# A change to a kernel

A Trainium2 kernel in Tile. Each change is traced through the code before it is run; then its result is given, and at the end why.

## The inputs

From the reference program:

~~~python
D_MODEL = 1024
BATCH = 1
SEQ = 1024
DEPTH = 1
CHUNK = 64
LEFT_CHUNKS = 8
BAND = (LEFT_CHUNKS + 1) * CHUNK
Q_BLOCK = 128
EPS = 1e-6
NEG = -1e30
A_HEADS = 8
A_HEAD_DIM = 64
A_WIDTH = A_HEADS * A_HEAD_DIM
REL_CLIP = 128
B_HEADS = 4
B_HEAD_DIM = 64
B_V_DIM = 2 * B_HEAD_DIM
B_QK_WIDTH = B_HEADS * 2 * B_HEAD_DIM
B_WIDTH = B_HEADS * B_V_DIM
T5_BUCKETS = 32
T5_MAX_DIST = 128
N_BRANCH = 2
D_FF = 2816
MIX_IN = 3 * A_WIDTH + 2 * B_QK_WIDTH + B_WIDTH + N_BRANCH * D_MODEL
SPLITS = list(np.cumsum([A_WIDTH, A_WIDTH, A_WIDTH, B_QK_WIDTH, B_QK_WIDTH, B_WIDTH]).tolist())
kernel_name = "hybrid_chunk_band_diff_attn_gated_macaron"
_drawn_inputs = setup_inputs
def setup_inputs(seed: int = 0) -> dict:
    key = jax.random.key(seed)
    ks = jax.random.split(key, 24)
    def dense(k, shape, fan_in):
        return jax.random.normal(k, shape, jnp.float32) * (fan_in ** -0.5)
    def gain(k, shape):
        return 1.0 + 0.05 * jax.random.normal(k, shape, jnp.float32)
    L = DEPTH
    return {
        "x": jax.random.normal(ks[0], (BATCH, SEQ, D_MODEL), jnp.float32),
        "ffn1_norm": gain(ks[1], (L, D_MODEL)),
        "ffn1_w_in": dense(ks[2], (L, D_MODEL, 2 * D_FF), D_MODEL),
        "ffn1_w_out": dense(ks[3], (L, D_FF, D_MODEL), D_FF),
        "mix_norm": gain(ks[4], (L, D_MODEL)),
        "w_mix_in": dense(ks[5], (L, D_MODEL, MIX_IN), D_MODEL),
        "b_gate": 0.02 * jax.random.normal(ks[6], (L, N_BRANCH * D_MODEL), jnp.float32),
        "rel_bias_a": 0.1 * jax.random.normal(ks[7], (L, A_HEADS, 2 * REL_CLIP + 1), jnp.float32),
        "lambda_q1": 0.1 * jax.random.normal(ks[8], (L, B_HEAD_DIM), jnp.float32),
        "lambda_k1": 0.1 * jax.random.normal(ks[9], (L, B_HEAD_DIM), jnp.float32),
        "lambda_q2": 0.1 * jax.random.normal(ks[10], (L, B_HEAD_DIM), jnp.float32),
        "lambda_k2": 0.1 * jax.random.normal(ks[11], (L, B_HEAD_DIM), jnp.float32),
        "subln_g": gain(ks[12], (L, B_V_DIM)),
        "t5_bias": 0.1 * jax.random.normal(ks[13], (B_HEADS, T5_BUCKETS), jnp.float32),
        "w_branch_a": dense(ks[14], (L, A_WIDTH, D_MODEL), A_WIDTH),
        "w_branch_b": dense(ks[15], (L, B_WIDTH, D_MODEL), B_WIDTH),
        "w_o": dense(ks[16], (L, D_MODEL, D_MODEL), D_MODEL),
        "ffn2_norm": gain(ks[17], (L, D_MODEL)),
        "ffn2_w_in": dense(ks[18], (L, D_MODEL, 2 * D_FF), D_MODEL),
        "ffn2_w_out": dense(ks[19], (L, D_FF, D_MODEL), D_FF),
        "final_norm": gain(ks[20], (D_MODEL,)),
    }
def setup_inputs(seed=0):
    import zlib
    import numpy as np
    out = dict(_drawn_inputs(seed))
    spreads = {}
    factors = {'b_gate': 8.0,
     'rel_bias_a': 8.0,
     'lambda_k1': 8.0,
     'lambda_q2': 8.0,
     'subln_g': 3.158,
     't5_bias': 2.675,
     'ffn2_norm': 3.146}
    for name, (base, spread) in spreads.items():
        noise = np.random.default_rng([zlib.crc32(name.encode()), seed]).standard_normal(out[name].shape)
        drawn = base * np.exp(spread * noise) if base else spread * noise
        out[name] = __import__('jax').numpy.asarray(drawn.astype(out[name].dtype))
    for name, factor in factors.items():
        out[name] = (out[name] * factor).astype(out[name].dtype)
    return out
~~~

## The kernel

This version passes the check below. Parts that the changes do not touch are left out, as marked.

~~~python
import math
from contextlib import ExitStack
import concourse.bass as bass
import concourse.tile as tile
from concourse import mybir
from concourse.masks import make_identity
from concourse._compat import with_exitstack
F32 = mybir.dt.float32
F32R = mybir.dt.float32r
AF = mybir.ActivationFunctionType
ALU = mybir.AluOpType
PSUM = bass.MemoryType.PSUM
DRAM = bass.MemoryType.DRAM
P = 128
S = 1024
D = 1024
NT = S // P
KT = D // P
HALF = 512
FF = 2816
NF = FF // P
A_HEADS, A_DIM = 8, 64
B_HEADS, B_DIM = 4, 64
REL_CLIP = 128
EPS = 1e-6
BIG = 1e30
LAMBDA_INIT = 0.8 - 0.6 * math.exp(0.0)
QA, KA, VA, QB, KB, VB, GATE = 0, 512, 1024, 1536, 2048, 2560, 3072
# ... lines 29 to 35 left out
]
RAW, WU, TF, TT = 6, 20, 8, 3
SPARE = ("T3", "N4", "B22")
SPARE1 = ()
FST = 1
RATE = (.5, .5, .5, .5)
WA = 640
EA = 768
WB = 1024
EB = 1152
@with_exitstack
def hybrid_layer_kernel(ctx, tc, x, ffn1_norm, ffn1_w_in, ffn1_w_out, mix_norm, w_mix_in,
                        b_gate, rel_bias_a, lambda_q1, lambda_k1, lambda_q2, lambda_k2,
                        subln_g, t5_bias, w_branch_a, w_branch_b, w_o, ffn2_norm,
                        ffn2_w_in, ffn2_w_out, final_norm, out):
    nc = tc.nc
    x, out = x[0], out[0]
    w_mix = w_mix_in[0]
    const = ctx.enter_context(tc.tile_pool(name="const", bufs=1))
    small = ctx.enter_context(tc.tile_pool(name="small", bufs=4))
    sb = ctx.enter_context(tc.tile_pool(name="sb", bufs=1))
    dram = ctx.enter_context(tc.tile_pool(name="dram", bufs=1, space=DRAM))
    def big(shape, name, dtype=F32R):
        return sb.tile(shape, dtype, tag="big", bufs=14, name=name)
    def raw_tile(shape, name="raw", dtype=F32):
        return sb.tile(shape, dtype, tag="raw", bufs=RAW, name=name)
    def unit(shape, name="unit"):
        return sb.tile(shape, F32R, tag="w", bufs=WU, name=name)
    def temp(shape, name="temp"):
        return sb.tile(shape, F32, tag="f", bufs=TF, name=name)
    def wtemp(shape, name, dtype=F32):
        return sb.tile(shape, dtype, tag="t", bufs=TT, name=name)
    def branch_unit(shape, name):
        return wtemp(shape, name, F32R)
    ident = const.tile([P, P], F32, name="ident")
    make_identity(nc, ident)
    junk = const.tile([P, HALF], mybir.dt.bfloat16, name="junk")
    neg_half = const.tile([P, 1], F32, name="neg_half")
    nc.vector.memset(neg_half, -0.5)
    def split(src, hi, lo, scale=None, on_pool=False):
        if scale is None:
            nc.scalar.copy(out=hi, in_=src)
        else:
            nc.scalar.activation(out=hi, in_=src, func=AF.Copy, scale=scale)
        h = hi.bitcast(F32)
        if scale is None:
            (nc.gpsimd if on_pool else nc.vector).tensor_tensor(out=lo, in0=src, in1=h, op=ALU.subtract)
        else:
            nc.vector.scalar_tensor_tensor(out=lo, in0=src, scalar=scale, in1=h,
                                           op0=ALU.mult, op1=ALU.subtract)
    def split_units(src, make=unit, on_pool=False):
        hi, lo = (make(list(src.shape), n) for n in ("whi", "wlo"))
        split(src, hi, lo, on_pool=on_pool)
        return hi, lo
    def add(out_, a, b, op=ALU.add):
        nc.vector.tensor_tensor(out=out_, in0=a, in1=b, op=op)
    def w_cols(w, c0, n, k0=0, nk=KT):
        return w.rearrange("(k p) f -> p k f", p=P)[:, k0:k0 + nk, c0:c0 + n]
    def load(src, tile_):
        nc.sync.dma_start(out=tile_, in_=src)
        return tile_
    def move(eng, dst, src):
        eng.dma_start(out=dst.bitcast(F32), in_=src.bitcast(F32))
    def mm3(ps, a, b, first, last):
        nc.tensor.matmul(ps, a[0], b[0], start=first, stop=False)
        nc.tensor.matmul(ps, a[0], b[1], start=False, stop=False)
        nc.tensor.matmul(ps, a[1], b[0], start=False, stop=last)
    def load_gain(g):
        t = sb.tile([P, D], F32, tag="gain", bufs=1, name="gain")
        nc.scalar.dma_start(out=t, in_=g.partition_broadcast(P))
        return t
    def rsqrt(v):
        r = small.tile([P, 1], F32, tag="r", name="r")
        nc.gpsimd.tensor_tensor(out=r, in0=v, in1=neg_half, op=ALU.pow)
        return r
    def rstd_row(xt):
        ssq = small.tile([P, 2], F32, tag="ssq", name="ssq")
        for d in range(2):
            nc.scalar.activation(out=junk, in_=xt[:, d * HALF:(d + 1) * HALF], func=AF.Square,
                                 scale=D ** -0.5, accum_out=ssq[:, d:d + 1])
        v = small.tile([P, 1], F32, tag="v", name="v")
        nc.vector.scalar_tensor_tensor(out=v, in0=ssq[:, 0:1], scalar=EPS, in1=ssq[:, 1:2],
                                       op0=ALU.add, op1=ALU.add)
        return rsqrt(v)
    PRODUCTS = (("A11", "B11"), ("A12", "B21"), ("S1", "T1"), ("S2", "T2"),
                ("S3", "T3"), ("S4", "B22"), ("A22", "N4"))
    U_OPS = tuple(a for a, _ in PRODUCTS)
    def new_u():
        return {n: tuple(big([P, 4, HALF], f"{n}{c}") for c in "hl") for n in U_OPS}
    def norm_pair(pr, xt, gain, u, ps):
        diag = []
        for h in range(2):
            r = rstd_row(xt[h])
            dg = small.tile([P, P], F32, tag="dg", bufs=3, name="dg")
            nc.vector.tensor_scalar(out=dg, in0=ident, scalar1=r, scalar2=None, op0=ALU.mult)
            diag.append(dg)
            for d in range(2):
                c = slice(d * HALF, (d + 1) * HALF)
                nc.gpsimd.tensor_tensor(out=xt[h][:, c], in0=xt[h][:, c], in1=gain[:, c], op=ALU.mult)
        c = slice(pr * P, (pr + 1) * P)
        def block(h, d):
            tr = ps.tile([P, 4, P], F32, tag="tr", bufs=2, name="tr")
            for k in range(4):
                nc.tensor.matmul(tr[:, k, :], xt[h][:, d * HALF + k * P:d * HALF + (k + 1) * P], diag[h],
                                 start=True, stop=True)
            return tr
        def put(name, src, on_pool=False):
            hi, lo = u[name]
            split(src, hi[:, :, c], lo[:, :, c], on_pool=on_pool)
        a21 = temp([P, 4, P], "a21")
        nc.scalar.copy(out=a21, in_=block(1, 0))
        a22 = block(1, 1)
        s1 = temp([P, 4, P], "s1")
        add(s1, a22, a21)
        put("A22", a22)
        a11 = block(0, 0)
        put("A11", a11)
        s2, s3, s4 = (temp([P, 4, P], f"s{n}") for n in (2, 3, 4))
        add(s2, s1, a11, ALU.subtract)
        add(s3, a11, a21, ALU.subtract)
        a12 = block(0, 1)
        put("A12", a12)
        add(s4, a12, s2, ALU.subtract)
        for n, s in (("S1", s1), ("S2", s2), ("S4", s4), ("S3", s3)):
            put(n, s, n in ("S4", "S3"))
    def weight_ops(blocks, shape, on_pool=()):
        t = {}
        def diff(name, a, b):
            t[name] = wtemp(shape, name)
            add(t[name], a, b, ALU.subtract)
            return t[name]
        def get(name):
            if name == "T1":
                diff("T1", blocks["B12"], blocks["B11"])
            elif name == "T2":
                diff("T2", blocks["B22"], t["T1"])
            elif name == "T3":
                diff("T3", blocks["B22"], blocks["B12"])
            elif name == "N4":
                diff("N4", blocks["B21"], t["T2"])
            return split_units(t[name] if name in t else blocks[name], on_pool=name in on_pool)
        return get
    class Combine:
        def __init__(self, ps, shape, sink):
            self.ps, self.shape, self.sink, self.held = ps, shape, sink, {}
        def acc(self):
            n = math.prod(self.shape[1:])
            full = self.ps.tile([P, HALF], F32, tag="mm", bufs=6, name="prod")[:, :n]
            return full if len(self.shape) == 2 else full.rearrange("p (a b) -> p a b", a=self.shape[1])
        def after(self, m, p):
            h = self.held
            if m == 0:
                h["u"] = temp(self.shape, "u")
                nc.scalar.copy(out=h["u"], in_=p)
            elif m == 1:
                c11 = temp(self.shape, "c11")
                add(c11, p, h["u"])
                self.sink(0, 0, c11)
            elif m == 2:
                h["p5"] = p
            elif m == 3:
                add(h["u"], p, h["u"])
                h["c12"] = temp(self.shape, "c12")
                add(h["c12"], h["p5"], h["u"])
            elif m == 4:
                add(h["u"], p, h["u"])
                c22 = temp(self.shape, "c22")
                add(c22, h["p5"], h["u"])
                self.sink(1, 1, c22)
            elif m == 5:
                add(h["c12"], p, h["c12"])
                self.sink(0, 1, h["c12"])
            else:
                add(h["u"], p, h["u"])
                self.sink(1, 0, h["u"])
    def weights(w, c1, c2, on_pool=()):
        r1, r2 = (load(w_cols(w, c, P), raw_tile([P, KT, P])) for c in (c1, c2))
        return weight_ops({"B11": r1[:, :4], "B21": r1[:, 4:], "B12": r2[:, :4], "B22": r2[:, 4:]},
                          [P, 4, P], on_pool)
    def weights_now(*args):
        get = weights(*args)
        return {bn: get(bn) for _, bn in PRODUCTS}.get
    def strassen_t(get, u, ps, make_sink, pieces=1):
        n = HALF // pieces
        ops = {}
        for piece in range(pieces):
            c = slice(piece * n, (piece + 1) * n)
            ch = Combine(ps, [P, n], make_sink(piece * n, n))
            for m, (an, bn) in enumerate(PRODUCTS):
                if piece == 0:
                    ops[bn] = get(bn)
                acc = ch.acc()
                for k in range(4):
                    mm3(acc, [v[:, k, :] for v in ops[bn]], [v[:, k, c] for v in u[an]], k == 0, k == 3)
                ch.after(m, acc)
    def ffn_in(w_in, first, u, ps, h_d, extra=None):
        silu = []
        for j in range(NF):
            if j == 4 and extra:
                with tc.issue_after(silu[-1].ins):
                    extra(ps)
            def make_sink(c0, n, j=j):
                keep = {}
                def sink(th, blk, ap):
                    if blk == 0:
                        silu.append(nc.scalar.activation(out=ap, in_=ap, func=AF.Silu))
                    keep[th, blk] = ap
                    if (th, 0) in keep and (th, 1) in keep:
                        h = keep[th, 1]
                        nc.vector.tensor_tensor(out=h, in0=h, in1=keep[th, 0], op=ALU.mult)
                        nc.sync.dma_start(out=h_d[j][:, th * HALF + c0:th * HALF + c0 + n], in_=h)
                return sink
            strassen_t(first if j == 0 else weights(w_in, j * P, FF + j * P), u, ps, make_sink, 2 if j == 0 else 1)
    def ffn_out(w_out, h_d, x_src, x_part, ps, finish):
        xu = [big([P, 2, D], "x", F32) for _ in range(NT // 2)]
        xs = [xu[t // 2][:, t % 2, :] for t in range(NT)]
        for t in range(NT):
            nc.scalar.dma_start(out=xs[t], in_=x_src[t])
        groups = [range(j, j + 2) for j in range(0, NF, 2)]
        for g, js in enumerate(groups):
            last = g == len(groups) - 1
            hs, ws = [], []
            for j in js:
                hr = load(h_d[j], raw_tile([P, S]))
                wr = load(w_out[j * P:(j + 1) * P, :], raw_tile([P, D]))
                hs.append([split_units(hr[:, c * HALF:(c + 1) * HALF]) for c in range(2)])
                ws.append([split_units(wr[:, c * HALF:(c + 1) * HALF]) for c in range(2)])
            for t in ([4, 0, 5, 1, 6, 2, 7, 3] if last else range(NT)):
                xt = xs[t]
                if last and x_part:
                    xt = load(x_part[t], raw_tile([P, D], "xt"))
                tc_ = slice((t % 4) * P, (t % 4 + 1) * P)
                for dh in range(2):
                    c = slice(dh * HALF, (dh + 1) * HALF)
                    po = ps.tile([P, HALF], F32, tag="mm", bufs=6, name="po")
                    for n in range(len(js)):
                        mm3(po, [v[:, tc_] for v in hs[n][t // 4]], ws[n][dh], n == 0, n == len(js) - 1)
                    nc.vector.scalar_tensor_tensor(out=xt[:, c], in0=po, scalar=0.5, in1=xt[:, c],
                                                   op0=ALU.mult, op1=ALU.add)
                if last:
                    finish(t, xt)
                elif x_part and g == len(groups) - 2:
                    nc.sync.dma_start(out=x_part[t], in_=xt)
    def drams(n, shape, name, dtype=F32):
        return [dram.tile(shape, dtype, name=f"{name}{i}") for i in range(n)]
    h_d = drams(NF, [P, S], "h")
    x_part = drams(NT, [P, D], "xp")
    x_mid = drams(NT, [P, D], "xm")
# ... lines 284 to 287 left out
    g_d = drams(2 * KT, [P, S], "g")
    ta_d = drams(KT, [P, S], "ta")
    diag_a = dram.tile([A_HEADS, P, EA], F32, name="diag_a")
    diag_b = dram.tile([B_HEADS, P, EB], F32, name="diag_b")
    rows = lambda a: [a[t * P:(t + 1) * P, :] for t in range(NT)]
    gsub = const.tile([P, 1], F32, name="gsub")
    bg = const.tile([P, 16], F32, name="bg")
    neg_lam = const.tile([P, 1], F32, name="neg_lam")
    lams = []
    def skewed(diag, h, length, p0, p1, c0, c1):
        return bass.AP(diag.tensor, diag.offset + h * P * length + P - 1 + p0 * (length - 1) + c0,
                       [[length - 1, p1 - p0], [1, c1 - c0]])
    def setup(ps):
        def stage(shape, name):
            return sb.tile(shape, F32, tag="gain", bufs=1, name=name)
# ... lines 303 to 308 left out
        tb = small.tile([B_HEADS, 32], F32, tag="tb", bufs=1, name="tb")
# ... lines 310 to 320 left out
        far = small.tile([64, 64], F32, tag="far", bufs=1, name="far")
# ... lines 322 to 327 left out
        for q, k in ((lambda_q1, lambda_k1), (lambda_q2, lambda_k2)):
            qk = []
            for v in (q, k):
                vt = small.tile([P, B_DIM], F32, tag="lv", bufs=2, name="lv")
                nc.scalar.dma_start(out=vt, in_=v[0].partition_broadcast(P))
                qk.append(vt)
            dot = small.tile([P, 1], F32, tag="dot", name="dot")
            nc.vector.tensor_tensor_reduce(out=qk[0], in0=qk[0], in1=qk[1], scale=1.0, scalar=0.0,
                                           op0=ALU.mult, op1=ALU.add, accum_out=dot)
            lams.append(dot)
        nc.scalar.dma_start(out=gsub, in_=subln_g[0].rearrange("(p o) -> p o", o=1))
        nc.vector.tensor_scalar(out=gsub, in0=gsub, scalar1=1.0 - LAMBDA_INIT, scalar2=None, op0=ALU.mult)
        bg_rows = stage([16, P], "bg_rows")
        nc.scalar.dma_start(out=bg_rows, in_=b_gate[0].rearrange("(j p) -> j p", p=P))
        trb = ps.tile([P, 4, P], F32, tag="tr", bufs=2, name="trb")
        nc.tensor.transpose(trb[:, 0, :16], bg_rows, ident[:16, :16])
        nc.vector.tensor_copy(out=bg, in_=trb[:, 0, :16])
    with tc.tile_pool(name="ps1", bufs=1, space=PSUM) as ps:
        u = new_u()
        for pr in range(4):
            xt = [raw_tile([P, D], "xt") for _ in range(2)]
            for h in range(2):
                load(rows(x)[pr + 4 * h], xt[h])
            if pr == 0:
                gain = load_gain(ffn1_norm[0])
            if pr == FST:
                first = weights_now(ffn1_w_in[0], 0, FF, SPARE1)
            norm_pair(pr, xt, gain, u, ps)
        ffn_in(ffn1_w_in[0], first, u, ps, h_d, setup)
        gain = load_gain(mix_norm[0])
        u2 = {}
        pair = {}
        def finish1(t, xt):
            if not u2:
                u2.update(new_u())
            nc.sync.dma_start(out=x_mid[t], in_=xt)
            pair[t // 4] = xt
            if t < 4:
                norm_pair(t, [pair[0], pair[1]], gain, u2, ps)
        ffn_out(ffn1_w_out[0], h_d, rows(x), x_part, ps, finish1)
        def project_v(br, c0):
            rw = [load(w_cols(w_mix, c0, HALF, 2 * r, 2), raw_tile([P, 2, HALF])) for r in range(4)]
            gets = [weight_ops({"B11": rw[q][:, :, :256], "B12": rw[q][:, :, 256:],
                                "B21": rw[2 + q][:, :, :256], "B22": rw[2 + q][:, :, 256:]},
                               [P, 2, 256]) for q in range(2)]
            def make_sink(a):
                def sink(th, blk, ap):
                    for s in range(2):
                        o = sb.tile([P, HALF], F32R, tag="f", bufs=TF, name="vo")
                        if br == 0:
                            hi = bass.AP(o.tensor, o.offset, [o.ap[0], [256, 2], [192, 2], [1, 64]])
                            lo = bass.AP(o.tensor, o[:, 64:65].offset, [o.ap[0], [256, 2], [64, 2], [1, 64]])
                            src = ap[:, s, :].rearrange("p (a b d) -> p a b d", a=2, b=2)
                        else:
                            hi, lo = (o.rearrange("p (h c d) -> p h c d", h=2, c=2)[:, :, c, :] for c in range(2))
                            src = ap[:, s, :].rearrange("p (h d) -> p h d", h=2)
                        split(src, hi, lo)
                        t = 4 * th + 2 * a + s
                        move(nc.sync, v_d[br][t * P:(t + 1) * P, blk * HALF:(blk + 1) * HALF], o)
                return sink
            ch = [Combine(ps, [P, 2, 256], make_sink(a)) for a in range(2)]
            for ms in ((0, 1, 2), (3, 4), (5, 6)):
                ops = {}
                for a in range(2):
                    for m in ms:
                        an, bn = PRODUCTS[m]
                        if a == 0:
                            ops[m] = [g(bn) for g in gets]
                        acc = ch[a].acc()
                        for s in range(2):
                            c = slice((2 * a + s) * P, (2 * a + s + 1) * P)
                            for k in range(4):
                                mm3(acc[:, s, :], [v[:, k, c] for v in u2[an]],
                                    [v[:, k % 2, :] for v in ops[m][k // 2]], k == 0, k == 3)
                        ch[a].after(m, acc)
        def qk_sink(n):
            def make_sink(c0, w):
                def sink(th, blk, ap):
                    hi = sb.tile([P, w], F32R, tag="f", bufs=TF, name="qkh")
                    lo = ap.bitcast(F32R)
                    split(ap, hi, ap, scale=-0.125 if blk == 0 else None)
                    for c, v in enumerate((hi, lo)):
                        move(nc.sync, (k_d if blk else q_d)[n][c, :, th * HALF + c0:th * HALF + c0 + w], v)
                return sink
            return make_sink
        def gate_sink(j):
            def make_sink(c0, w):
                def sink(th, blk, ap):
                    nc.scalar.activation(out=ap, in_=ap, func=AF.Sigmoid, bias=bg[:, KT * blk + j:KT * blk + j + 1])
                    nc.sync.dma_start(out=g_d[KT * blk + j][:, th * HALF + c0:th * HALF + c0 + w], in_=ap)
                return sink
            return make_sink
        for n in range(8):
            q0, k0 = (QA, KA) if n < 4 else (QB, KB)
            strassen_t(weights(w_mix, q0 + (n % 4) * P, k0 + (n % 4) * P, () if n else SPARE),
                       u2, ps, qk_sink(n), 1 if n else 2)
            if n < 2:
                project_v(n, (VA, VB)[n])
        for j in range(KT):
            strassen_t(weights(w_mix, GATE + j * P, GATE + D + j * P), u2, ps, gate_sink(j))
    ys = []
    with tc.tile_pool(name="ps2", bufs=1, space=PSUM) as ps:
        e1, e2 = (small.tile([P, 1], F32, tag="le", bufs=2, name="le") for _ in range(2))
        nc.scalar.activation(out=e1, in_=lams[0], func=AF.Exp)
        nc.scalar.activation(out=e2, in_=lams[1], func=AF.Exp)
        nc.vector.tensor_tensor(out=e2, in0=e2, in1=e1, op=ALU.subtract)
        nc.vector.tensor_scalar(out=neg_lam, in0=e2, scalar1=-LAMBDA_INIT, scalar2=None, op0=ALU.add)
        def load_qkv(n):
            qs, ks = big([P, 2, S], "qs"), big([P, 2, S], "ks")
            for h in range(2):
                for c in range(2):
                    half = slice(64 * (h ^ c), 64 * (h ^ c) + 64)
                    move(nc.sync, qs[half, h, :], q_d[n][c, 64 * h:64 * h + 64, :])
            for c in range(2):
                move(nc.sync, ks[64 * c:64 * c + 64], k_d[n][0].rearrange("(h p) s -> p h s", p=64))
            kl = big([P, 2, S], "kl")
            move(nc.sync, kl[:, 0, :], k_d[n][1])
# ... lines 445 to 447 left out
        def scores(qkv, h, i, k0, w):
# ... lines 449 to 451 left out
            sc = ps.tile([P, 2, HALF], F32, tag="sc", bufs=2, name="sc")
# ... lines 453 to 458 left out
        def softmax(sc, n, nb, dst, rs):
            mn = small.tile([P, 1], F32, tag="mn", name="mn")
            d3 = dst.rearrange("p (n w) -> p n w", n=n)
            nc.vector.tensor_tensor_reduce(out=d3, in0=sc, in1=nb.rearrange("p (n w) -> p n w", n=n),
                                           scale=1.0, scalar=3e38, op0=ALU.add, op1=ALU.min, accum_out=mn)
            nc.scalar.activation(out=dst, in_=dst, func=AF.Exp, bias=mn, scale=-1.0, accum_out=rs)
        def transpose_p(blocks):
            pt = ps.tile([P, 4, P], F32, tag="pt", bufs=2, name="pt")
            for b, p in enumerate(blocks):
                nc.tensor.transpose(pt[:, b, :], p, ident)
            return split_units(pt[:, :len(blocks), :].rearrange("p b q -> p (b q)"))
        def bias_rows(dst, diag, h, length, w):
            nc.sync.dma_start(out=dst, in_=skewed(diag, h, length, 0, P, 0, w))
        def run(jobs, filler=None):
            live = []
            for step, job in enumerate(list(jobs) + [None] * 4):
                for g in [job] + live[::-1] if job else live[::-1]:
                    next(g, None)
                live = (live + [job] if job else live)[-4:]
        def jobs_a(pr):
            ctx_ = {}
            def job(sb_, h):
                if not ctx_:
                    ctx_["qkv"] = load_qkv(pr)
                    ctx_["y"] = big([P, 2, S], "y")
                    ys.append(ctx_["y"])
                    ctx_["nb"] = big([P, 2, S], "nb", F32)
                    for hh in range(2):
                        bias_rows(ctx_["nb"][:, hh, :WA], diag_a, 2 * pr + hh, EA, WA)
                qkv, y, nb = (ctx_[n] for n in ("qkv", "y", "nb"))
                vt = qkv[3]
                i0, i1 = 2 * sb_, 2 * sb_ + 1
                first = [max(0, i - 4) for i in (i0, i1)]
                slots = [(kb, s) for kb in range(first[1], i0 + 1) for s in range(2)]
                if first[0] < first[1]:
                    slots.append((first[0], 0))
                slots.append((i1, 1))
                pms = []
                for s, i in enumerate((i0, i1)):
                    w = (i - first[s] + 1) * P
                    sc, n = scores(qkv, h, i, first[s] * P, w)
                    pm = raw_tile([P, D], "pm")[:, :w]
                    rs = small.tile([P, 1], F32, tag="rs", name="rs")
                    softmax(sc, n, nb[:, h, WA - w:WA], pm, rs)
                    ri = small.tile([P, 1], F32, tag="ri", name="ri")
                    nc.vector.reciprocal(out=ri, in_=rs)
                    nc.gpsimd.tensor_tensor(out=pm, in0=pm, in1=ri.to_broadcast([P, w]), op=ALU.mult)
                    pms.append(pm)
                yield
                yield
                pts = []
                for u0 in range(0, len(slots), 4):
                    pts.append(transpose_p([pms[s][:, (kb - first[s]) * P:(kb - first[s] + 1) * P]
                                            for kb, s in slots[u0:u0 + 4]]))
                yield
                pv = ps.tile([P, 256], F32, tag="pv", bufs=2, name="pv")
                b = 0
                while b < len(slots):
                    kb, s = slots[b]
                    nq = 2 if b + 1 < len(slots) and slots[b + 1][0] == kb else 1
                    o = (b % 4) * P
                    for c in range(2):
                        nc.tensor.matmul(pv[:, s * P:(s + nq) * P], vt[:, kb, 128 * h:128 * h + 128],
                                         pts[b // 4][c][:, o:o + nq * P], start=(b == 0 and c == 0),
                                         stop=(b + nq == len(slots) and c == 1))
                    b += nq
                if h == 0:
                    ctx_["ysum"] = temp([P, 256], "ysum")
                ysum = ctx_["ysum"]
                rh, rl = slice(64 * h, 64 * h + 64), slice(64 - 64 * h, 128 - 64 * h)
                nc.scalar.copy(out=ysum[rh, :], in_=pv[rl, :])
                nc.vector.tensor_tensor(out=ysum[rh, :], in0=pv[rh, :], in1=ysum[rh, :], op=ALU.add)
                if h == 1:
                    c = slice(sb_ * 256, (sb_ + 1) * 256)
                    split(ysum, y[:, 0, c], y[:, 1, c], on_pool=True)
            return [job(sb_, h) for sb_ in range(4) for h in range(2)]
        def branch_a():
            for jj in range(KT // 2):
                wr = load(w_cols(w_branch_a[0], jj * 256, 256, 0, 4), sb.tile([P, 4, 256], F32, tag="gain", bufs=1, name="wa"))
                for j in (2 * jj, 2 * jj + 1):
                    w = split_units(wr[:, :, (j % 2) * P:(j % 2 + 1) * P], branch_unit)
                    for n in range(2):
                        c = slice(n * HALF, (n + 1) * HALF)
                        gl = load(g_d[j][:, c], temp([P, HALF], "gl"))
                        pb = ps.tile([P, HALF], F32, tag="pv", bufs=2, name="pb")
                        for k in range(4):
                            mm3(pb, [v[:, k, :] for v in w], [ys[k][:, v, c] for v in range(2)], k == 0, k == 3)
                        nc.vector.tensor_tensor(out=gl, in0=pb, in1=gl, op=ALU.mult)
                        nc.sync.dma_start(out=ta_d[j][:, c], in_=gl)
                        yield
        def jobs_b(hb, filler):
            ctx_ = {}
            def job(i):
                if not ctx_:
                    ctx_["qkv"] = load_qkv(4 + hb)
                    ctx_["y"] = big([P, 2, S], "y")
                    ys.append(ctx_["y"])
                    ctx_["nb"] = ctx_["qkv"][2][:, 1, :].bitcast(F32)
                    bias_rows(ctx_["nb"], diag_b, hb, EB, WB)
                qkv, y, nb = (ctx_[n] for n in ("qkv", "y", "nb"))
                vt = qkv[3]
                w = (i + 1) * P
                pr, rs = [], []
                for r in range(2):
                    sc, n = scores(qkv, r, i, 0, w)
                    pm = raw_tile([P, WB], "pm")[:, :w]
                    s_ = small.tile([P, 1], F32, tag="rs", name="rs")
                    softmax(sc, n, nb[:, WB - w:], pm, s_)
                    pr.append(pm)
                    rs.append(s_)
                r1, r2 = (small.tile([P, 1], F32, tag="ri", name="ri") for _ in range(2))
                nc.vector.reciprocal(out=r1, in_=rs[0])
                nc.vector.reciprocal(out=r2, in_=rs[1])
                nc.vector.scalar_tensor_tensor(out=r2, in0=r2, scalar=neg_lam, in1=rs[0],
                                               op0=ALU.mult, op1=ALU.mult)
                nc.scalar.activation(out=pr[1], in_=pr[1], func=AF.Copy, scale=r2)
                nc.gpsimd.tensor_tensor(out=pr[0], in0=pr[0], in1=pr[1], op=ALU.add)
                yield
                yield
                pts = []
                for b0 in range(0, i + 1, 4):
                    pts.append(transpose_p([pr[0][:, b * P:(b + 1) * P] for b in range(b0, min(b0 + 4, i + 1))]))
                due[0] += RATE[hb]
                while due[0] >= 1:
                    due[0] -= 1
                    next(filler, None)
                yield
                pv = ps.tile([P, 256], F32, tag="pv", bufs=2, name="pv")
                for kb in range(i + 1):
                    c = slice((kb % 4) * P, (kb % 4 + 1) * P)
                    pt = pts[kb // 4]
                    nc.tensor.matmul(pv, pt[0][:, c], vt[:, kb, :], start=kb == 0, stop=False)
                    nc.tensor.matmul(pv[:, 0:P], pt[1][:, c], vt[:, kb, 0:P], start=False, stop=kb == i)
                o1 = temp([P, P], "o1")
                nc.scalar.activation(out=o1, in_=pv[:, P:], func=AF.Copy, scale=r1)
                nc.vector.scalar_tensor_tensor(out=o1, in0=pv[:, 0:P], scalar=r1, in1=o1,
                                               op0=ALU.mult, op1=ALU.add)
                sq = temp([P, P], "sq")
                v = small.tile([P, 1], F32, tag="v", name="v")
                nc.vector.tensor_tensor_reduce(out=sq, in0=o1, in1=o1, scale=1.0 / P, scalar=EPS,
                                               op0=ALU.mult, op1=ALU.add, accum_out=v)
                dg = small.tile([P, P], F32, tag="dg", bufs=3, name="dg")
                nc.gpsimd.tensor_tensor(out=dg, in0=ident, in1=rsqrt(v).to_broadcast([P, P]), op=ALU.mult)
                yield
                tr = ps.tile([P, 4, P], F32, tag="pt", bufs=2, name="try")
                nc.tensor.matmul(tr[:, 0, :], o1, dg, start=True, stop=True)
                c = slice(i * P, (i + 1) * P)
                split(tr[:, 0, :], y[:, 0, c], y[:, 1, c], scale=gsub)
            return [job(i) for i in range(NT)]
        jobs = []
        for pr in range(4):
            jobs += jobs_a(pr)
        filler = branch_a()
        due = [0]
        for hb in range(4):
            jobs += jobs_b(hb, filler)
        run(jobs)
        for _ in filler:
            pass
    with tc.tile_pool(name="ps3", bufs=1, space=PSUM) as ps:
        def cols(v, g):
            return v.rearrange("p (h c) -> p h c", h=2)[:, :, g * 256:(g + 1) * 256]
        m0 = [big([P, 4, HALF], f"m0{c}") for c in "hlhl"]
        m1 = [big([P, 4, HALF], f"m0{c}") for c in "hlhl"]
        ms = [[], []]
        for jj in range(KT // 2):
            wr = load(w_cols(w_branch_b[0], jj * 256, 256, 0, 4), raw_tile([P, 4, 256]))
            for j in (2 * jj, 2 * jj + 1):
                w = split_units(wr[:, :, (j % 2) * P:(j % 2 + 1) * P], branch_unit)
                for g in range(2):
                    gl = load(cols(g_d[KT + j], g), temp([P, 2, 256], "gl"))
                    ta = load(cols(ta_d[j], g), temp([P, 2, 256], "tA"))
                    pb = ps.tile([P, HALF], F32, tag="mm", bufs=6, name="pb").rearrange("p (h c) -> p h c", h=2)
                    for k in range(4):
                        mm3(pb, [v[:, k, :] for v in w], [cols(ys[4 + k][:, v, :], g) for v in range(2)],
                            k == 0, k == 3)
                    nc.vector.tensor_tensor(out=gl, in0=pb, in1=gl, op=ALU.mult)
                    nc.vector.tensor_tensor(out=gl, in0=gl, in1=ta, op=ALU.add)
                    m = ([m0[2 * (j // 4) + c][:, j % 4, :] for c in range(2)] if g == 0 else
                         [m1[2 * (j // 4) + c][:, j % 4, :] for c in range(2)])
                    split(gl.rearrange("p h c -> p (h c)"), *m)
                    ms[g].append(m)
        gain = load_gain(ffn2_norm[0])
        u3 = None
        for g in range(2):
            toks = [2 * g + 4, 2 * g, 2 * g + 5, 2 * g + 1]
            xt = {t: load(x_mid[t], raw_tile([P, D], "xt")) for t in toks}
            if g == 1:
                first = weights_now(ffn2_w_in[0], 0, FF, SPARE1)
            for dh in range(2):
                c = slice(dh * HALF, (dh + 1) * HALF)
                for group in ([toks] if (g, dh) != (1, 1) else [toks[:2], toks[2:]]):
                    po = {t: ps.tile([P, HALF], F32, tag="mm", bufs=6, name="po") for t in group}
                    for k in range(KT):
                        w = split_units(load(w_o[0][k * P:(k + 1) * P, c], wtemp([P, HALF], "wr")))
                        for t in group:
                            n = 2 * (t // 4) + t % 2
                            mm3(po[t], [v[:, n * P:(n + 1) * P] for v in ms[g][k]], w, k == 0, k == KT - 1)
                    for t in group:
                        nc.vector.tensor_tensor(out=xt[t][:, c], in0=po[t], in1=xt[t][:, c], op=ALU.add)
                        if dh == 1:
                            nc.sync.dma_start(out=x_mix[t], in_=xt[t])
                            if t < 4:
                                if u3 is None:
                                    u3 = new_u()
                                norm_pair(t, [xt[t], xt[t + 4]], gain, u3, ps)
        ffn_in(ffn2_w_in[0], first, u3, ps, h_d)
        gain_f = load_gain(final_norm)
        def finish2(t, xt):
            o = raw_tile([P, D], "o")
            r = rstd_row(xt)
            for d in range(2):
                c = slice(d * HALF, (d + 1) * HALF)
                nc.vector.scalar_tensor_tensor(out=o[:, c], in0=xt[:, c], scalar=r, in1=gain_f[:, c],
                                               op0=ALU.mult, op1=ALU.mult)
                nc.sync.dma_start(out=out[t * P:(t + 1) * P, c], in_=o[:, c])
        ffn_out(ffn2_w_out[0], h_d, x_mix, None, ps, finish2)
_INS = ['x', 'ffn1_norm', 'ffn1_w_in', 'ffn1_w_out', 'mix_norm', 'w_mix_in', 'b_gate', 'rel_bias_a',
        'lambda_q1', 'lambda_k1', 'lambda_q2', 'lambda_k2', 'subln_g', 't5_bias', 'w_branch_a',
        'w_branch_b', 'w_o', 'ffn2_norm', 'ffn2_w_in', 'ffn2_w_out', 'final_norm']
_OUTS = [((1, S, D), 'float32')]
def kernel(**inputs):
# ... lines 681 to 686 left out
    arrays, args = {}, []
    for name in _INS:
        a = _np.ascontiguousarray(inputs[name])
        arrays[f"in_{name}_dram"] = a
        args.append(nc.dram_tensor(f"in_{name}_dram", a.shape, _mybir.dt.from_np(a.dtype), kind="ExternalInput").ap())
    for i, (shape, dtype) in enumerate(_OUTS):
        dt = _mybir.dt.from_np(_np.dtype(dtype))
        args.append(nc.dram_tensor(f"out_{i}_dram", shape, dt, kind="ExternalOutput").ap())
# ... lines 695 to 700 left out
~~~

## The check

Each version is built for the chip and then run in the instruction-level simulator with its race detector on. The run must end, and the outputs must be finite and agree with the reference within bounds. A version can fail by a data race, a semaphore race, a deadlock, NaN or inf, wrong values, a read of memory that it has not written, or a refusal by the build. The simulator fills memory that was never written with NaN and refuses most reads of bytes that still belong to an earlier tile. Tile gives a tile its slot at its first write; tiles of one tag take their slots in the order in which the code first writes them, while other ready work may be reordered; a deadlock over slots is found when the kernel is built.

## Change 1, to the kernel above

~~~diff
--- before.py
+++ after.py
@@ -36,9 +36,10 @@
 ]
 RAW, WU, TF, TT = 6, 20, 8, 3
 SPARE = ("T3", "N4", "B22")
-SPARE1 = ()
-FST = 1
+POS1, POS2, POS3 = 1,3,3
 RATE = (.5, .5, .5, .5)
+ORD = (4, 5, 0, 1, 6, 7, 2, 3)
+BAT = {}
 WA = 640
 EA = 768
 WB = 1024
@@ -65,6 +66,8 @@
         return sb.tile(shape, F32, tag="f", bufs=TF, name=name)
     def wtemp(shape, name, dtype=F32):
         return sb.tile(shape, dtype, tag="t", bufs=TT, name=name)
+    def branch_raw():
+        return sb.tile([P, 4, 256], F32, tag="gain", bufs=1, name="wb")
     def branch_unit(shape, name):
         return wtemp(shape, name, F32R)
     ident = const.tile([P, P], F32, name="ident")
@@ -122,7 +125,7 @@
     U_OPS = tuple(a for a, _ in PRODUCTS)
     def new_u():
         return {n: tuple(big([P, 4, HALF], f"{n}{c}") for c in "hl") for n in U_OPS}
-    def norm_pair(pr, xt, gain, u, ps):
+    def norm_pair(pr, xt, gain, u, ps, on_vector=False):
         diag = []
         for h in range(2):
             r = rstd_row(xt[h])
@@ -131,7 +134,8 @@
             diag.append(dg)
             for d in range(2):
                 c = slice(d * HALF, (d + 1) * HALF)
-                nc.gpsimd.tensor_tensor(out=xt[h][:, c], in0=xt[h][:, c], in1=gain[:, c], op=ALU.mult)
+                (nc.vector if on_vector else nc.gpsimd).tensor_tensor(
+                    out=xt[h][:, c], in0=xt[h][:, c], in1=gain[:, c], op=ALU.mult)
         c = slice(pr * P, (pr + 1) * P)
         def block(h, d):
             tr = ps.tile([P, 4, P], F32, tag="tr", bufs=2, name="tr")
@@ -212,9 +216,6 @@
         r1, r2 = (load(w_cols(w, c, P), raw_tile([P, KT, P])) for c in (c1, c2))
         return weight_ops({"B11": r1[:, :4], "B21": r1[:, 4:], "B12": r2[:, :4], "B22": r2[:, 4:]},
                           [P, 4, P], on_pool)
-    def weights_now(*args):
-        get = weights(*args)
-        return {bn: get(bn) for _, bn in PRODUCTS}.get
     def strassen_t(get, u, ps, make_sink, pieces=1):
         n = HALF // pieces
         ops = {}
@@ -228,7 +229,12 @@
                 for k in range(4):
                     mm3(acc, [v[:, k, :] for v in ops[bn]], [v[:, k, c] for v in u[an]], k == 0, k == 3)
                 ch.after(m, acc)
-    def ffn_in(w_in, first, u, ps, h_d, extra=None):
+            if piece < pieces - 1:
+                yield
+    def run_all(gen):
+        for _ in gen:
+            pass
+    def ffn_in(w_in, u, ps, h_d, extra=None):
         silu = []
         for j in range(NF):
             if j == 4 and extra:
@@ -245,7 +251,7 @@
                         nc.vector.tensor_tensor(out=h, in0=h, in1=keep[th, 0], op=ALU.mult)
                         nc.sync.dma_start(out=h_d[j][:, th * HALF + c0:th * HALF + c0 + n], in_=h)
                 return sink
-            strassen_t(first if j == 0 else weights(w_in, j * P, FF + j * P), u, ps, make_sink, 2 if j == 0 else 1)
+            yield from strassen_t(weights(w_in, j * P, FF + j * P, () if j else SPARE), u, ps, make_sink, 1 if j else 2)
     def ffn_out(w_out, h_d, x_src, x_part, ps, finish):
         xu = [big([P, 2, D], "x", F32) for _ in range(NT // 2)]
         xs = [xu[t // 2][:, t % 2, :] for t in range(NT)]
@@ -344,27 +350,18 @@
         nc.vector.tensor_copy(out=bg, in_=trb[:, 0, :16])
     with tc.tile_pool(name="ps1", bufs=1, space=PSUM) as ps:
         u = new_u()
+        ffn1 = ffn_in(ffn1_w_in[0], u, ps, h_d, setup)
         for pr in range(4):
             xt = [raw_tile([P, D], "xt") for _ in range(2)]
             for h in range(2):
                 load(rows(x)[pr + 4 * h], xt[h])
             if pr == 0:
                 gain = load_gain(ffn1_norm[0])
-            if pr == FST:
-                first = weights_now(ffn1_w_in[0], 0, FF, SPARE1)
-            norm_pair(pr, xt, gain, u, ps)
-        ffn_in(ffn1_w_in[0], first, u, ps, h_d, setup)
-        gain = load_gain(mix_norm[0])
+            norm_pair(pr, xt, gain, u, ps, pr == 0)
+            if pr == POS1:
+                next(ffn1)
+        run_all(ffn1)
         u2 = {}
-        pair = {}
-        def finish1(t, xt):
-            if not u2:
-                u2.update(new_u())
-            nc.sync.dma_start(out=x_mid[t], in_=xt)
-            pair[t // 4] = xt
-            if t < 4:
-                norm_pair(t, [pair[0], pair[1]], gain, u2, ps)
-        ffn_out(ffn1_w_out[0], h_d, rows(x), x_part, ps, finish1)
         def project_v(br, c0):
             rw = [load(w_cols(w_mix, c0, HALF, 2 * r, 2), raw_tile([P, 2, HALF])) for r in range(4)]
             gets = [weight_ops({"B11": rw[q][:, :, :256], "B12": rw[q][:, :, 256:],
@@ -417,15 +414,51 @@
                     nc.sync.dma_start(out=g_d[KT * blk + j][:, th * HALF + c0:th * HALF + c0 + w], in_=ap)
                 return sink
             return make_sink
-        for n in range(8):
-            q0, k0 = (QA, KA) if n < 4 else (QB, KB)
-            strassen_t(weights(w_mix, q0 + (n % 4) * P, k0 + (n % 4) * P, () if n else SPARE),
-                       u2, ps, qk_sink(n), 1 if n else 2)
-            if n < 2:
-                project_v(n, (VA, VB)[n])
-        for j in range(KT):
-            strassen_t(weights(w_mix, GATE + j * P, GATE + D + j * P), u2, ps, gate_sink(j))
+        def mixer_in():
+            for n in range(8):
+                q0, k0 = (QA, KA) if n < 4 else (QB, KB)
+                yield from strassen_t(weights(w_mix, q0 + (n % 4) * P, k0 + (n % 4) * P, () if n else SPARE),
+                           u2, ps, qk_sink(n), 1 if n else 2)
+                if n < 2:
+                    project_v(n, (VA, VB)[n])
+            for j in range(KT):
+                yield from strassen_t(weights(w_mix, GATE + j * P, GATE + D + j * P), u2, ps, gate_sink(j))
+        gain = load_gain(mix_norm[0])
+        pair = {}
+        def finish1(t, xt):
+            if not u2:
+                u2.update(new_u())
+            nc.sync.dma_start(out=x_mid[t], in_=xt)
+            pair[t // 4] = xt
+            if t < 4:
+                norm_pair(t, [pair[0], pair[1]], gain, u2, ps)
+                if t == POS2:
+                    next(mix)
+        mix = mixer_in()
+        ffn_out(ffn1_w_out[0], h_d, rows(x), x_part, ps, finish1)
+        run_all(mix)
     ys = []
+    ms = [[], []]
+    def cols(v, g):
+        return v.rearrange("p (h c) -> p h c", h=2)[:, :, g * 256:(g + 1) * 256]
+    def branch_b(g, acc):
+        mt = [big([P, 4, HALF], "m") for _ in range(4)]
+        for jj in range(KT // 2):
+            wr = load(w_cols(w_branch_b[0], jj * 256, 256, 0, 4), branch_raw())
+            for j in (2 * jj, 2 * jj + 1):
+                w = split_units(wr[:, :, (j % 2) * P:(j % 2 + 1) * P], branch_unit)
+                gl = load(cols(g_d[KT + j], g), temp([P, 2, 256], "gl"))
+                ta = load(cols(ta_d[j], g), temp([P, 2, 256], "tA"))
+                pb = acc().rearrange("p (h c) -> p h c", h=2)
+                for k in range(4):
+                    mm3(pb, [v[:, k, :] for v in w], [cols(ys[4 + k][:, v, :], g) for v in range(2)],
+                        k == 0, k == 3)
+                nc.vector.tensor_tensor(out=gl, in0=pb, in1=gl, op=ALU.mult)
+                nc.vector.tensor_tensor(out=gl, in0=gl, in1=ta, op=ALU.add)
+                m = [mt[2 * (j // 4) + c][:, j % 4, :] for c in range(2)]
+                split(gl.rearrange("p h c -> p (h c)"), *m)
+                ms[g].append(m)
+                yield
     with tc.tile_pool(name="ps2", bufs=1, space=PSUM) as ps:
         e1, e2 = (small.tile([P, 1], F32, tag="le", bufs=2, name="le") for _ in range(2))
         nc.scalar.activation(out=e1, in_=lams[0], func=AF.Exp)
@@ -534,7 +567,7 @@
             return [job(sb_, h) for sb_ in range(4) for h in range(2)]
         def branch_a():
             for jj in range(KT // 2):
-                wr = load(w_cols(w_branch_a[0], jj * 256, 256, 0, 4), sb.tile([P, 4, 256], F32, tag="gain", bufs=1, name="wa"))
+                wr = load(w_cols(w_branch_a[0], jj * 256, 256, 0, 4), branch_raw())
                 for j in (2 * jj, 2 * jj + 1):
                     w = split_units(wr[:, :, (j % 2) * P:(j % 2 + 1) * P], branch_unit)
                     for n in range(2):
@@ -546,7 +579,7 @@
                         nc.vector.tensor_tensor(out=gl, in0=pb, in1=gl, op=ALU.mult)
                         nc.sync.dma_start(out=ta_d[j][:, c], in_=gl)
                         yield
-        def jobs_b(hb, filler):
+        def jobs_b(hb, fill_a, fill_b):
             ctx_ = {}
             def job(i):
                 if not ctx_:
@@ -571,8 +604,8 @@
                 nc.vector.reciprocal(out=r2, in_=rs[1])
                 nc.vector.scalar_tensor_tensor(out=r2, in0=r2, scalar=neg_lam, in1=rs[0],
                                                op0=ALU.mult, op1=ALU.mult)
-                nc.scalar.activation(out=pr[1], in_=pr[1], func=AF.Copy, scale=r2)
-                nc.gpsimd.tensor_tensor(out=pr[0], in0=pr[0], in1=pr[1], op=ALU.add)
+                nc.vector.scalar_tensor_tensor(out=pr[0], in0=pr[1], scalar=r2, in1=pr[0],
+                                               op0=ALU.mult, op1=ALU.add)
                 yield
                 yield
                 pts = []
@@ -581,7 +614,11 @@
                 due[0] += RATE[hb]
                 while due[0] >= 1:
                     due[0] -= 1
-                    next(filler, None)
+                    next(fill_a, None)
+                if hb == 3 and ORD.index(i) in BAT:
+                    run_all(fill_a)
+                    for _ in range(BAT[ORD.index(i)]):
+                        next(fill_b)
                 yield
                 pv = ps.tile([P, 256], F32, tag="pv", bufs=2, name="pv")
                 for kb in range(i + 1):
@@ -591,8 +628,9 @@
                     nc.tensor.matmul(pv[:, 0:P], pt[1][:, c], vt[:, kb, 0:P], start=False, stop=kb == i)
                 o1 = temp([P, P], "o1")
                 nc.scalar.activation(out=o1, in_=pv[:, P:], func=AF.Copy, scale=r1)
-                nc.vector.scalar_tensor_tensor(out=o1, in0=pv[:, 0:P], scalar=r1, in1=o1,
-                                               op0=ALU.mult, op1=ALU.add)
+                o2 = temp([P, P], "o2")
+                nc.scalar.activation(out=o2, in_=pv[:, :P], func=AF.Copy, scale=r1)
+                nc.gpsimd.tensor_tensor(out=o1, in0=o1, in1=o2, op=ALU.add)
                 sq = temp([P, P], "sq")
                 v = small.tile([P, 1], F32, tag="v", name="v")
                 nc.vector.tensor_tensor_reduce(out=sq, in0=o1, in1=o1, scale=1.0 / P, scalar=EPS,
@@ -604,47 +642,27 @@
                 nc.tensor.matmul(tr[:, 0, :], o1, dg, start=True, stop=True)
                 c = slice(i * P, (i + 1) * P)
                 split(tr[:, 0, :], y[:, 0, c], y[:, 1, c], scale=gsub)
-            return [job(i) for i in range(NT)]
+            return [job(i) for i in (ORD if hb == 3 else range(NT))]
         jobs = []
         for pr in range(4):
             jobs += jobs_a(pr)
-        filler = branch_a()
+        fill_a = branch_a()
+        fill_b = branch_b(0, lambda: ps.tile([P, HALF], F32, tag="pv", bufs=2, name="pb"))
         due = [0]
         for hb in range(4):
-            jobs += jobs_b(hb, filler)
+            jobs += jobs_b(hb, fill_a, fill_b)
         run(jobs)
-        for _ in filler:
-            pass
+        run_all(fill_a)
+        run_all(fill_b)
     with tc.tile_pool(name="ps3", bufs=1, space=PSUM) as ps:
-        def cols(v, g):
-            return v.rearrange("p (h c) -> p h c", h=2)[:, :, g * 256:(g + 1) * 256]
-        m0 = [big([P, 4, HALF], f"m0{c}") for c in "hlhl"]
-        m1 = [big([P, 4, HALF], f"m0{c}") for c in "hlhl"]
-        ms = [[], []]
-        for jj in range(KT // 2):
-            wr = load(w_cols(w_branch_b[0], jj * 256, 256, 0, 4), raw_tile([P, 4, 256]))
-            for j in (2 * jj, 2 * jj + 1):
-                w = split_units(wr[:, :, (j % 2) * P:(j % 2 + 1) * P], branch_unit)
-                for g in range(2):
-                    gl = load(cols(g_d[KT + j], g), temp([P, 2, 256], "gl"))
-                    ta = load(cols(ta_d[j], g), temp([P, 2, 256], "tA"))
-                    pb = ps.tile([P, HALF], F32, tag="mm", bufs=6, name="pb").rearrange("p (h c) -> p h c", h=2)
-                    for k in range(4):
-                        mm3(pb, [v[:, k, :] for v in w], [cols(ys[4 + k][:, v, :], g) for v in range(2)],
-                            k == 0, k == 3)
-                    nc.vector.tensor_tensor(out=gl, in0=pb, in1=gl, op=ALU.mult)
-                    nc.vector.tensor_tensor(out=gl, in0=gl, in1=ta, op=ALU.add)
-                    m = ([m0[2 * (j // 4) + c][:, j % 4, :] for c in range(2)] if g == 0 else
-                         [m1[2 * (j // 4) + c][:, j % 4, :] for c in range(2)])
-                    split(gl.rearrange("p h c -> p (h c)"), *m)
-                    ms[g].append(m)
         gain = load_gain(ffn2_norm[0])
-        u3 = None
+        u3 = {}
+        ffn2 = ffn_in(ffn2_w_in[0], u3, ps, h_d)
         for g in range(2):
+            if g == 1:
+                run_all(branch_b(1, lambda: ps.tile([P, HALF], F32, tag="mm", bufs=6, name="pb")))
             toks = [2 * g + 4, 2 * g, 2 * g + 5, 2 * g + 1]
             xt = {t: load(x_mid[t], raw_tile([P, D], "xt")) for t in toks}
-            if g == 1:
-                first = weights_now(ffn2_w_in[0], 0, FF, SPARE1)
             for dh in range(2):
                 c = slice(dh * HALF, (dh + 1) * HALF)
                 for group in ([toks] if (g, dh) != (1, 1) else [toks[:2], toks[2:]]):
@@ -659,10 +677,12 @@
                         if dh == 1:
                             nc.sync.dma_start(out=x_mix[t], in_=xt[t])
                             if t < 4:
-                                if u3 is None:
-                                    u3 = new_u()
+                                if not u3:
+                                    u3.update(new_u())
                                 norm_pair(t, [xt[t], xt[t + 4]], gain, u3, ps)
-        ffn_in(ffn2_w_in[0], first, u3, ps, h_d)
+                                if t == POS3:
+                                    next(ffn2)
+        run_all(ffn2)
         gain_f = load_gain(final_norm)
         def finish2(t, xt):
             o = raw_tile([P, D], "o")
~~~

### Trace

1. Hunks, in order.
   - Constants: `SPARE1`/`FST` go; `POS1, POS2, POS3 = 1,3,3`, `ORD` and an empty `BAT` arrive.
   - `branch_raw()`: one `[P, 4, 256]` tile, tag `gain`, bufs 1.
   - `norm_pair`: gain multiply on vector when `on_vector`.
   - `weights_now` removed; `strassen_t` and `ffn_in` become generators; `run_all` drains them.
   - ps1: `next(ffn1)` after pair 1; `mixer_in` generator, `next(mix)` in `finish1` at t = 3.
   - `branch_b(g, acc)`: tags `gain`, `t`, `f`, `big` (4 tiles `m`), and PSUM `pv` or `mm`.
   - `jobs_b`: p1 + r2·p2 in one vector operation; o1/o2 by scalar copies and a gpsimd add; last head in `ORD`.
   - ps2 tail: drains `fill_a`, `fill_b`.
   - ps3: `load_gain(ffn2_norm[0])`, then in the g loop `run_all(branch_b(1, ...))` at g = 1; `u3` filled at t = 0; `next(ffn2)` at t = 3.

2. Generators in ps1. Does piece 0 of `ffn1` read unwritten columns? Pairs 0 and 1 write columns 0:256 of each `u` tile by `c = slice(pr * P, (pr + 1) * P)`. Piece 0 has n = 256 and c = 0:256. `next(ffn1)` comes after `norm_pair` of pair 1; the yield is after piece 0, where all seven operands have been fetched. The 14 units stay live across pairs 2 and 3, which use `raw`, `f`, `big` and `tr` but no `w` unit. Piece 1 reads 256:512 after pair 3. Closed by `if pr == POS1`.

3. `setup` in ps1 stages through tag `gain`, at j = 4, inside `run_all(ffn1)`. The ffn1 gain's last reader, pair 3, is traced before that. `load_gain(mix_norm[0])` follows `run_all(ffn1)`, so one slot serves in turn: ffn1 gain, stages, mix gain. No reader of an older tile comes after a younger one's first write.

4. `finish1` runs in the order 4, 0, 5, 1, 6, 2, 7, 3. `next(mix)` at t = 3 falls after `norm_pair(3, ...)`, the last accessor of the mix gain and the last writer of `u2`. `mix` is bound before `ffn_out` is called. The 16 units of the last FFN group have their last matmuls for t = 3 traced before `finish(t, xt)`, so the 14 new ones can get slots. Closes.

5. `jobs_b` arithmetic. Formerly p2·r2 was formed and added to p1; now `in0=pr[1], scalar=r2, in1=pr[0]` with mult then add: the same value. `o2` reads PSUM on scalar, and the gpsimd add takes `o1` and `o2`, both SBUF `temp` tiles; the Trainium skill's PSUM page bars GpSimd from PSUM, and no operand here is PSUM. One more `f` tile per job is short-lived. `ORD` permutes 0..7, each job writes its own column slice of `y`, and the first job sets up `ctx_`. `BAT` is empty, so the `next(fill_b)` branch never runs.

6. `branch_b(0)` at the end of ps2: `run_all(fill_a)` comes first, so every `ta_d` write is traced before its reads. `big` there: four live `ys[4..7]` plus four `m` tiles, within 14. The `wb` loads in `gain` follow branch_a's, each read only by its own pair of j. Closes.

7. Tag `gain` in ps3. Which tiles want its single slot, in first-write order? After branch_b(0)'s four: G = `gain = load_gain(ffn2_norm[0])`, then at g = 1 W0..W3 from `wr = load(w_cols(w_branch_b[0], ...), branch_raw())`, then `gain_f`. G is read in `norm_pair` by `in1=gain[:, c]`.
   - g = 0: tokens 4, 0, 5, 1; `norm_pair(0)` and `norm_pair(1)` read G.
   - g = 1: branch_b(1) is drained first, so W0 needs the slot now.
   - g = 1, dh = 1: `norm_pair(2)` and `norm_pair(3)` read G again, later in the code than W0.

8. Could G be given up before pairs 2 and 3? A tile's release depends on all its accessors, and both pairs use the same Python object `gain`; nothing reloads it in between. So W0's DMA waits for pair 3's multiply.

9. Can pair 2 or 3 run without W0? Their `xt` is `xt[t]` after `in0=po[t], in1=xt[t]`, and `po[t]` is accumulated by `mm3(po[t], [... for v in ms[g][k]], w, ...)` with g = 1. `ms[1]` holds slices of `mt`, written by `split(gl..., *m)` from `pb`, whose stationary operands `w` are split from `wr` = W0 onward. The chain is W0 ← release of G ← norm_pair(2), (3) ← po ← ms[1] ← W0. It is a closed cycle, and reordering ready work cannot open it, since every link is a data dependency or the one slot. The removed code loaded these weights into `raw_tile([P, 4, 256])` and before `load_gain`, so it had no such link.

10. Tag `big`, briefly. Does `u3` fit beside branch_b(1)'s needs? At t = 0, g = 0, `u3.update(new_u())` wants 14 slots. `ys[4..7]` are still needed by branch_b(1), so 4 of 14 stay held, leaving 10 once branch_b(0)'s `m` tiles are free. `norm_pair` writes A22, A11, A12, S1, S2 (10 tiles), then S4 and S3 find none. The four `m` tiles of branch_b(1) are first written after those, so they queue behind. `ys` can be released only when all eight j of branch_b(1) have run, and each j holds a `gl` from the 8 `f` slots until its split into `m`; s4 and s3 of pairs 0 and 1 hold four of these. Even once `ys` are released, the 14 `u3` tiles fill the tag until `ffn2` has read them, `ffn2` needs pairs 2 and 3, and these need the four `m` tiles that queue behind: this is a second cycle. In the code before, only m1's four tiles were held, and they freed after g = 1's matmuls, which needed no new `big`.

11. Rest of ps3: `next(ffn2)` at t = 3 follows the last `norm_pair`, and `u3` is the same dict that `ffn_in` was given. PSUM tags there are `mm` 6 and `tr` 2, eight banks. No further fault.

12. Weighing: the `gain` cycle is certain on every schedule and arises while slots are assigned, before any simulated instruction; the `big` cycle is of the same kind. The lines left out do not bear on either. The forecast is a slot deadlock, found by the build.

Verdict before the run: it deadlocks (chance of passing: 3 in 100).

### Result

The version deadlocked.

~~~text
DeadlockException: Deadlock detected!
Tile wb_14688 (needed by I-14689, InstDMACopy from kernel.py::98) is waiting for a slot of tag 'gain' of pool 'sb' (bufs=1); all of that tag's slots are held by gain_14220.
Tile S4h_14544 (needed by I-14610, InstTensorCopy from kernel.py::80) is waiting for a slot of tag 'big' of pool 'sb' (bufs=14); all of that tag's slots are held by A11h_14534, A11l_14535, A12h_14536, A12l_14537, A22h_14546, A22l_14547, S1h_14538, S1l_14539, S2h_14540, S2l_14541, y_11564, y_12103, y_12691, y_13279.
Tile raw_15650 (needed by I-15651, InstDMACopy from kernel.py::98) is waiting for a slot of tag 'raw' (without tag= or offset=, a tile's tag is its name) of pool 'sb' (bufs=6); all of that tag's slots are held by raw_15392, raw_15394, xt_14896, xt_14898, xt_14900, xt_14902.
Tile gl_14746 (needed by I-14747, InstDMACopy from kernel.py::98) is waiting for a slot of tag 'f' of pool 'sb' (bufs=8); all of that tag's slots are held by gl_14694, gl_14719, s3_14594, s3_14664, s4_14595, s4_14665, tA_14696, tA_14721.
If the tiles on a line above must be live at the same time, raise bufs= for their tag or give some of them another tag.
  line 715, in kernel: with _tile.TileContext(nc, schedule_with_timeline_sim=True) as tc:
~~~

## Trying a fix

Steps 7 to 10 found it: `wb_14688` waits behind `gain_14220`. `S4h_14544` waits on ten `u3` tiles and four `y` tiles, and `gl_14746` waits on two `s3`, two `s4`. Draining `branch_b(1)` before `load_gain` and the token loop cuts both cycles.

~~~diff
--- before.py
+++ after.py
@@ -656,10 +656,9 @@
         run_all(fill_b)
     with tc.tile_pool(name="ps3", bufs=1, space=PSUM) as ps:
+        run_all(branch_b(1, lambda: ps.tile([P, HALF], F32, tag="mm", bufs=6, name="pb")))
         gain = load_gain(ffn2_norm[0])
         u3 = {}
         ffn2 = ffn_in(ffn2_w_in[0], u3, ps, h_d)
         for g in range(2):
-            if g == 1:
-                run_all(branch_b(1, lambda: ps.tile([P, HALF], F32, tag="mm", bufs=6, name="pb")))
             toks = [2 * g + 4, 2 * g, 2 * g + 5, 2 * g + 1]
             xt = {t: load(x_mid[t], raw_tile([P, D], "xt")) for t in toks}
~~~

All `wb` tiles now precede the norm gain. Tag `big` holds four `y` and eight `m` tiles, 12 of 14; later ten `u3` tiles fit beside the second four `m`, which free without new `big` slots. At most six `f` tiles wait with `S4` and `S3` before the last group. The early `next(ffn2)` follows pair 3, and its two `raw` tiles can take released slots. A hidden later fault is the remaining risk, and a small one. Chance of passing: 91 in 100.

The patched version passed the check.

The run confirms that draining `branch_b(1, ...)` before `load_gain` and the token loop removes both cycles, and that no later fault fails the check; the patched version was not run on a chip. The patch cures the fault for the check. It gives up the place of that block between the two token groups. `branch_b(0, ...)`, `branch_raw()`, `ORD` and the early `next(ffn2)` stay.

## Why change 1 failed

The rule is the stated one: the tiles of one tag take slots in the order of their first writes, and a slot is held until its tile's last accessor. A younger tile that can get its slot only from an older tile must therefore not feed that older tile's last reader, directly or through waits for other slots. With another slot free for the younger tile, such a dependency is harmless. Before the change both halves of `ms` were computed ahead of `load_gain` and of `u3`, so `ys` had no reader left when the `u3` tiles asked for slots.

On a chip. The build stops while the instructions are being ordered, so no program exists and nothing reaches a chip.

The trace in hindsight. The forecast was right. Steps 7 to 9 decided it for the `gain` line, and step 10 predicted the `big` line and the four `s3` and `s4` tiles in the `f` line. The `raw` line was not named; it is likely downstream of the other waits. Step 3 partly rests on `setup` lines left out. The patched version keeps the generators, the `o2` arithmetic, `ORD` and `branch_b(0, ...)`, and it passed, in agreement with steps 2 and 4 to 6; step 11's reading of `next(ffn2)` at t = 3 holds as well. With `BAT` empty, the `next(fill_b)` branch stayed untried.

To carry over. When a load is moved into a one-slot tag between another tile's first write and its last reader, check whether that reader depends on the load. When a block moves later, check which slots its inputs now hold while younger tiles of that tag wait.
